# A change to a kernel

A Trainium2 kernel in raw Bass for eight cores. Each change is traced through the code before it is run; then its result is given, and at the end why.

## The inputs

From the reference program:

~~~python
D_MODEL = 1024
BATCH = 1
SEQ = 1024
DEPTH = 1
CHUNK = 64
Q_BLOCK = 128
HEAD_DIM = D_MODEL // 16
N_HEADS_DIFF = D_MODEL // 256
N_HEADS_SB = D_MODEL // 128
DIFF_QK_WIDTH = N_HEADS_DIFF * 2 * HEAD_DIM
DIFF_V_WIDTH = N_HEADS_DIFF * 2 * HEAD_DIM
SB_WIDTH = N_HEADS_SB * HEAD_DIM
N_BRANCHES = 2
IN_WIDTH = 2 * DIFF_QK_WIDTH + DIFF_V_WIDTH + 3 * SB_WIDTH + N_BRANCHES * D_MODEL
D_FF = ((8 * D_MODEL // 3 + 255) // 256) * 256
CONV_WIDTH = 3
N_BUCKETS = 32
MAX_DISTANCE = 128
NORM_EPS = 1e-6
kernel_name = "hybrid_diff_stickbreak_convffn_block"
_drawn_inputs = setup_inputs
def setup_inputs(seed: int = 0) -> dict:
    key = jax.random.key(seed)
    ks = jax.random.split(key, 20)
    f32 = jnp.float32
    nrm = lambda k, shape, s: jax.random.normal(k, shape, f32) * s
    return {
        "x": nrm(ks[0], (BATCH, SEQ, D_MODEL), 1.0),
        "norm_mix_g": 1.0 + nrm(ks[1], (DEPTH, D_MODEL), 0.02),
        "w_in": nrm(ks[2], (DEPTH, D_MODEL, IN_WIDTH), D_MODEL ** -0.5),
        "diff_lambda_q1": nrm(ks[3], (DEPTH, HEAD_DIM), 0.1),
        "diff_lambda_k1": nrm(ks[4], (DEPTH, HEAD_DIM), 0.1),
        "diff_lambda_q2": nrm(ks[5], (DEPTH, HEAD_DIM), 0.1),
        "diff_lambda_k2": nrm(ks[6], (DEPTH, HEAD_DIM), 0.1),
        "diff_subln_g": 1.0 + nrm(ks[7], (DEPTH, 2 * HEAD_DIM), 0.02),
        "rel_bias": nrm(ks[8], (N_BUCKETS, N_HEADS_DIFF), 0.5),
        "w_branch_diff": nrm(ks[9], (DEPTH, DIFF_V_WIDTH, D_MODEL), DIFF_V_WIDTH ** -0.5),
        "w_branch_sb": nrm(ks[10], (DEPTH, SB_WIDTH, D_MODEL), SB_WIDTH ** -0.5),
        "w_out": nrm(ks[11], (DEPTH, D_MODEL, D_MODEL), D_MODEL ** -0.5),
        "norm_ffn_g": 1.0 + nrm(ks[12], (DEPTH, D_MODEL), 0.02),
        "w_ffn_up": nrm(ks[13], (DEPTH, D_MODEL, 2 * D_FF), D_MODEL ** -0.5),
        "ffn_conv_w": nrm(ks[14], (DEPTH, CONV_WIDTH, D_FF), CONV_WIDTH ** -0.5),
        "ffn_conv_b": nrm(ks[15], (DEPTH, D_FF), 0.02),
        "w_ffn_down": nrm(ks[16], (DEPTH, D_FF, D_MODEL), D_FF ** -0.5),
        "norm_final_g": 1.0 + nrm(ks[17], (D_MODEL,), 0.02),
    }
def setup_inputs(seed=0):
    import zlib
    import numpy as np
    out = dict(_drawn_inputs(seed))
    spreads = {}
    factors = {'norm_mix_g': 2.876,
     'diff_lambda_q1': 4.769,
     'diff_lambda_k1': 3.463,
     'diff_lambda_q2': 8.0,
     'diff_subln_g': 6.245,
     'norm_ffn_g': 4.03,
     'ffn_conv_b': 5.586,
     'norm_final_g': 2.871}
    for name, (base, spread) in spreads.items():
        noise = np.random.default_rng([zlib.crc32(name.encode()), seed]).standard_normal(out[name].shape)
        drawn = base * np.exp(spread * noise) if base else spread * noise
        out[name] = __import__('jax').numpy.asarray(drawn.astype(out[name].dtype))
    for name, factor in factors.items():
        out[name] = (out[name] * factor).astype(out[name].dtype)
    return out
~~~

## The kernel

This version passes the check below. Parts that the changes do not touch are left out, as marked.

~~~python
from contextlib import ExitStack
import numpy as np
import concourse.bass as bass
from concourse import mybir
CORES = 8
P = 128
D = 1024
S = 1024
KT = D // P
HD = D // 16
OWN = S // CORES
HALO = 2
Q = OWN + HALO
Q0 = S - Q
# ... lines 15 to 22 left out
WIN = 2 * P
# ... lines 24 to 36 left out
def weight_slots():
    s = []
    def k_blocks(fam, a, b):
        s.extend([("K", fam, i) for i in range(a, b)])
    def v_halves(fam, u):
        s.extend([("V", fam, u, h) for h in range(2)])
# ... lines 43 to 51 stand in the diff
    k_blocks("d", 3, 4)
    one("Q", "d", 3)
    v_halves("d", 1)
    k_blocks("s", 0, 2)
    v_halves("s", 0)
# ... lines 57 to 74 left out
SLOTS = weight_slots()
NS = len(SLOTS)
FIRST_OUT = SLOTS.index(("out", 0))
FIRST_HELD = SLOTS.index(("gate", 2 * KT - HELD))
# ... lines 79 to 85 stand in the diff
    for n in range(NS):
        turn = (n - SHARED) % (RAW_A + RAW_B)
        at.append(n % RAW_A if n < SHARED else (SHARED + turn) % RAW_A if turn < RAW_A else turn)
    for n, b in enumerate(at):
        out.append((b, fills.get(b, 0), last.get(b)))
        fills[b] = fills.get(b, 0) + 1
        last[b] = n
    return out
RAW_AT = raw_places()
def build(nc, t, out):
    ctx = ExitStack()
    def sem(name):
        return ctx.enter_context(nc.semaphore(name))
    def sbuf(stack, name, shape, dtype=f32):
        return stack.enter_context(nc.sbuf_tensor(name, shape, dtype))
    with ctx:
        PS = ctx.enter_context(nc.psum_tensor("PS", [P, 8, 512], f32))
        RA = sbuf(ctx, "RA", [P, RAW_A, 1024])
        WA = sbuf(ctx, "WA", [P, PAIRS, 2, 1024], f32r)
        ident = sbuf(ctx, "ident", [P, P])
        ones = sbuf(ctx, "ones", [P, P])
# ... lines 107 to 116 left out
        keep, g_ffn, g_sub, conv_b, far = (col[n] for n in ("keep", "g_ffn", "g_sub", "conv_b", "far"))
        conv_w = col["conv_w"].rearrange("p (d f) -> p d f", d=3)
        far_h = col["far_h"][0:HROWS, :]
        g_mix = sbuf(ctx, "g_mix", [P, KT])
# ... lines 121 to 126 stand in the diff
        lam = sbuf(ctx, "lam", [P, 1])
        sign = sbuf(ctx, "sign", [P, 1])
        mx2 = sbuf(ctx, "mx2", [P, 2, 2])
        nmax = sbuf(ctx, "nmax", [P, 2])
        esum = sbuf(ctx, "esum", [P, 2])
# ... lines 132 to 139 left out
        HT = sbuf(one, "HT", [P, 2, KT, S], f32r)
        two = ExitStack()
# ... lines 142 to 145 left out
        QZ = sbuf(three, "QZ", [P, 2, NH, HROWS], f32r)
        BT = sbuf(three, "BT", [P, NH, WIN])
        BTH = sbuf(three, "BTH", [HROWS, 2, WIN])
# ... lines 149 to 154 stand in the diff
        three = ExitStack()
        QB = sbuf(three, "QB", [P, NPAIR, 2, 2 * Q], f32r)
        ZC = sbuf(three, "ZC", [P, 4, 2 * Q])
        AB = sbuf(three, "AB", [P, 2, 2 * Q])
        WF = sbuf(three, "WF", [P, 3, 2 * Q])
        SPR = sbuf(three, "SPR", [P, 4, 2, 2 * Q], f32r)
        SU = sbuf(three, "SU", [P, 2, NH * Q])
        three.close()
# ... lines 163 to 170 stand in the diff
        two = ExitStack()
        T2 = sbuf(two, "T2", [P, 2, Q])
        MM = sbuf(two, "MM", [P, KT, Q])
        X1 = sbuf(two, "X1", [P, KT, Q])
# ... lines 175 to 190 left out
        RBW = sbuf(one, "RBW", [P, RAW_B, 1024])
        GD = sbuf(one, "GD", [P, KT, Q])
        GS = sbuf(one, "GS", [P, KT, Q])
# ... lines 194 to 206 stand in the diff
        s_lam, s_lame = sem("st_lambda"), sem("st_lambda_exp")
        s_bt, s_z, s_re = sem("st_bias"), sem("st_zeros"), sem("st_real_rstd")
        p_mm, k_hi = sem("pr_products"), sem("pr_keys_hi")
# ... lines 210 to 238 left out
        def raw(n):
            b = RAW_AT[n][0]
            return RA[:, b, :] if b < RAW_A else RBW[:, b - RAW_A, :]
        def pair(n):
            return WA[:, SPLIT.index(n) % PAIRS]
        def w_loaded(n):
            return raw_ld[RAW_AT[n][0]], 16 * (RAW_AT[n][1] + 1)
        def multiplied(n):
            kind, i = SLOTS[n][0], SLOTS[n][-1]
            if kind == "K":
                return p_mm, group_of[n, 1] + 1
            if kind == "V":
                halves = [m for m in range(n + 1) if SLOTS[m][0] == "V" and SLOTS[m][3] == 0]
                return (p_half, len(halves)) if i == 0 else (p_mm, group_of[n, 3] + 1)
            if kind in ("Q", "gate"):
                return p_mm, group_of[n, 0] + 1
            if kind == "diff_out":
                return p_mm, group_of[n, 1] + 1
# ... lines 257 to 267 stand in the diff
            if n in SPLIT:
                return pair(n).rearrange("p h (k c) -> p h k c", k=k)
            return raw(n).rearrange("p (k c) -> p k c", k=k)
        groups, group_of = [], {}
        turn = 0
        for n, s in enumerate(SLOTS[:FIRST_OUT]):
            if s[0] == "K":
                for c in range(2):
                    group_of[n, c] = len(groups)
                    groups.append(("K", s[1], s[2], c, (turn + c) % 4))
                turn += 2
# ... lines 279 to 285 stand in the diff
                    groups.append(("diff_out", None, 2 * s[1] + c, 0, (turn + c) % 4))
                turn += 2
            elif s[0] in ("Q", "gate"):
                group_of[n, 0] = len(groups)
# ... lines 290 to 294 left out
        def read(g):
            values = groups[g][0] == "V"
            return p_evv if values else p_evd, sum(1 for e in groups[:g + 1] if (e[0] == "V") == values)
        def wait_bank(pe, g):
            before = [e for e in range(g) if groups[e][4] == groups[g][4]]
            if before:
                pe.wait_ge(*read(before[-1]))
        def last_group(*key):
            return max(g for g in range(NG) if groups[g][:len(key)] == key)
        steps = []
        late = []
# ... lines 306 to 313 left out
        def project(n, fill):
            kind = SLOTS[n][0]
            done_or_begun = sum(1 for m in SPLIT if m <= n)
            in_reach = sum(1 for m in SPLIT if m < n + RAW_A)
            his, los = split_to(min(done_or_begun + PAIRS - 1, in_reach, SPLIT.index(LAST_VALUE) + 1))
            steps.extend(his)
# ... lines 320 to 326 stand in the diff
                steps.append(("mm", n, part))
                steps.extend([("ev", g) for g in done])
                if fill:
# ... lines 330 to 337 stand in the diff
                    late.append(group_of[n, part])
                elif kind in ("Q", "gate"):
                    late.append(group_of[n, 0])
                elif kind == "diff_out":
# ... lines 342 to 351 left out
        at = {s: [n for n, x in enumerate(SLOTS[:FIRST_OUT]) if x[:2] == s] for s in
              (("K", "d"), ("V", "d"), ("Q", "d"), ("K", "s"), ("V", "s"), ("Q", "s"))}
        n = 0
        def project_to(end, fill=()):
            nonlocal n
            fill = list(fill)
            while n < end:
                project(n, fill)
                n += 1
            for x in fill:
# ... lines 362 to 368 stand in the diff
        project_to(at["Q", "s"][0], diff_pair(1))
        project_to(at["K", "s"][2])
        order = [("sb", s) for s in range(-4, NT + 2)]
# ... lines 372 to 392 left out
        def stream_halves(*more):
            nonlocal n
            first, count = n, len(more) // 2
# ... lines 396 to 435 left out
        def bank(b, w=512):
            return PS[:, b, 0:w]
        def two_banks(b):
            return PS[:, b:b + 2, :].rearrange("p a s -> p (a s)")
# ... lines 440 to 455 left out
        with nc.Block() as block:
            @block.sync
            def _(sp):
                def x_load(k):
                    sp.dma_start(XT[:, k, :], t["xt"][k]).then_inc(x_ld[k], 16)
                def w_load(n):
                    if RAW_AT[n][2] is not None:
                        sp.wait_ge(*raw_free(RAW_AT[n][2]))
# ... lines 464 to 480 stand in the diff
                sp.dma_start(PR[0:HROWS, 1, 0:WIN], t["win_mask_h"]).then_inc(bt_ld, 16)
                for n in range(4, NS):
                    w_load(n)
                    if SLOTS[n] == ("a", 3):
                        sp.wait_ge(b_av, NT)
                        sp.dma_start(GF[:, :], t["norm_final_g"].rearrange("(a n) -> a n", a=1)
                                     .to_broadcast((P, D))).then_inc(gf_ld, 16)
                for c in (1, 0):
                    at = slice(c * 512, (c + 1) * 512)
                    sp.wait_ge(o_y[c], 1)
                    sp.dma_start(out[:, at], ZR[:, at]).then_inc(o_st, 16)
                sp.wait_ge(o_st, 2 * 16)
# ... lines 493 to 499 stand in the diff
                    if i >= PAIRS:
# ... lines 501 to 534 stand in the diff
                        act.wait_ge(p_mm, g + 1)
                        if fam == "d":
                            act.wait_ge(p_sc, 2 * i + part + 1)
                        else:
                            act.wait_ge(d_ex, [6, 6, 12, 12][i])
                        act.activation(KB[i][:, 0, part * 512:(part + 1) * 512], bank(b),
                                       ACT.Copy).then_inc(k_hi, 1)
                    elif kind == "V":
# ... lines 543 to 547 left out
                        for x in range(2):
                            k = 2 * part + x
                            last = act.activation(VB[i][:, k, :], PS[:, b, x * 256:(x + 1) * 256], ACT.Copy,
                                                  scale=rr[:, 2, k:k + 1])
                        last.then_inc(p_evv, 1)
                    elif kind == "Q":
                        act.wait_ge(*read(g))
                        if fam == "d":
                            act.activation(QD[:, i, 0, :], QF[:, i % 2, :], ACT.Copy).then_inc(q_hi, 2)
                        else:
                            act.wait_ge(s_z, 1)
                            for r in range(2):
                                act.activation(QB[64 * r:64 * r + 64, i, 0, r * Q:(r + 1) * Q],
                                               QF[64 * r:64 * r + 64, i % 2, :], ACT.Copy).then_inc(q_hi, 1)
                def score(i, n):
# ... lines 563 to 567 left out
                    act.activation(PR[0:rows, n, :], two_banks(4 + 2 * n)[0:rows, :], ACT.Exp,
                                   bias=nmax[0:rows, n:n + 1],
                                   accum_out=esum[0:rows, n:n + 1]).then_inc(d_ex, 1 if r >= 0 else 2)
                def turn_(i):
                    _, u, r = item(i)
                    if r < 0:
# ... lines 574 to 576 left out
                        act.activation(HS[:, :, :].rearrange("p (a k) c -> p a k c", a=2), halo_cols(MAP),
                                       ACT.Copy).then_inc(d_h2, 1)
# ... lines 579 to 585 left out
                def av(i):
# ... lines 587 to 590 left out
                def subln():
# ... lines 592 to 595 left out
                    for c in range(2):
                        act.activation(SU[:, 1, c * 2 * Q:(c + 1) * 2 * Q], bank(6 + c, 2 * Q), ACT.Ln,
                                       bias=eps[:, 0:1], scale=1.0 / P).then_inc(n_rt, 1)
                    act.wait_ge(n_rt, 2)
                    act.activation(SU[:, 1, :], SU[:, 1, :], ACT.Exp, scale=-0.5).then_inc(n_rc, 1)
                def sb(s):
                    if 0 <= s + 3 < NT and tiles[s + 3][1] < KT - 2:
# ... lines 603 to 606 left out
                        act.activation(ZC[:, x % 4, :], bank(4 + x % 2, 2 * Q), ACT.Copy,
                                       scale=rr[:, 1, tiles[x][1]:tiles[x][1] + 1]).then_inc(b_zc, 1)
# ... lines 609 to 616 left out
                    if 0 <= s + 2 < NT:
                        x = s + 2
                        act.wait_ge(b_e, x + 1)
                        act.activation(AB[:, x % 2, :], AB[:, x % 2, :], ACT.Ln, bias=1.0).then_inc(b_ln, 1)
                def y_last():
                    act.wait_ge(b_av, NT)
                    act.activation(Y[0:64, NH + NPAIR - 1, :], PS[0:64, 7, 0:Q], ACT.Copy).then_inc(b_yl, 1)
                def sigmoid():
                    act.wait_ge(*read(NG - 1))
                    for gates in (GD, GS):
                        act.activation(gates[:, :, :], gates[:, :, :], ACT.Sigmoid).then_inc(m_sg, 1)
                def norm_x(b):
                    act.wait_ge(o_x, b + 1)
                    act.activation(H2[:, b, :], X1[:, b, :], ACT.Copy, scale=g_ffn[:, b:b + 1]).then_inc(r_h, 1)
                    act.activation(X1S[:, b, :], X1[:, b, :], ACT.Square).then_inc(r_sq, 1)
                def norm2():
                    act.preload_act_table_set("natural_log_exp_and_others")
                    act.wait_ge(r_ss, 1)
                    act.activation(RS[:, 0, :], bank(6, Q), ACT.Ln, bias=eps[:, 0:1], scale=1.0 / D).then_inc(r_rt, 1)
                    act.wait_ge(r_rt, 1)
                    act.activation(RS[:, 1, :], RS[:, 0, :], ACT.Exp, scale=-0.5).then_inc(r_rc, 1)
                def conv(f):
# ... lines 639 to 641 left out
                    act.activation(FC[:, f % 2, :], FA[:, f % 2, HALO:Q], ACT.Identity,
                                   scale=conv_w[:, 2, f:f + 1], bias=conv_b[:, f:f + 1]).then_inc(f_c0, 1)
                def gelu(f):
# ... lines 645 to 649 left out
                    act.activation(GH[:, f % 4, 0, :], FP[:, f % 2, :], ACT.Copy).then_inc(f_h, 1)
                def final():
                    act.preload_act_table_set("natural_log_exp_and_others")
                    for c in range(2):
                        act.wait_ge(o_z, c + 1)
                        act.activation(junk[:, :], ZR[:, c * 512:(c + 1) * 512], ACT.Square,
                                       accum_out=ssq[:, c:c + 1]).then_inc(o_sq, 1)
                        act.wait_ge(o_sq, c + 1)
                    act.wait_ge(o_su, 1)
                    act.activation(ssq[:, 3:4], ssq[:, 2:3], ACT.Ln, bias=eps[:, 0:1], scale=1.0 / D).then_inc(o_rt, 1)
                    act.wait_ge(o_rt, 1)
                    act.activation(ssq[:, 0:1], ssq[:, 3:4], ACT.Exp, scale=-0.5).then_inc(o_rs, 1)
                    act.wait_ge(o_rs, 1)
                    act.wait_ge(o_g, 1)
                    act.activation(ZR[:, 512:1024], ZG, ACT.Copy, scale=ssq[:, 0:1]).then_inc(o_y[1], 1)
# ... lines 665 to 691 stand in the diff
                                      ALU.mult).then_inc(s_lam, 1)
# ... lines 693 to 698 stand in the diff
                    dve.scalar_tensor_tensor(lam[:, :], lam_e[:, 0:1], LAMBDA_INIT, lam_e[:, 1:2],
                                             ALU.add, ALU.subtract).then_inc(s_lam, 1)
                    dve.wait_ge(s_lam, 3)
                    dve.tensor_scalar(sign[MAP:2 * MAP, :], lam[MAP:2 * MAP, :], -1.0, None,
                                      ALU.mult).then_inc(s_lam, 1)
                    dve.tensor_scalar(g_sub_s[:, :], g_sub[:, :], 1.0 - LAMBDA_INIT, None, ALU.mult).then_inc(s_lam, 1)
                    dve.wait_ge(bt_ld, 4 * 16)
                    for h in range(NH):
                        dve.scalar_tensor_tensor(BT[:, h, :], BT[:, h, :], far[:, h:h + 1], PR[:, 0, 0:WIN],
                                                 ALU.subtract, ALU.add).then_inc(s_bt, 1)
                    for u in range(2):
                        dve.scalar_tensor_tensor(BTH[:, u, :], BTH[:, u, :], far_h[:, u:u + 1],
                                                 PR[0:HROWS, 1, 0:WIN], ALU.subtract, ALU.add).then_inc(s_bt, 1)
                def ev(g):
                    kind, fam, i, part, b = groups[g]
                    at = slice(part * 512, (part + 1) * 512)
# ... lines 715 to 717 left out
                    if kind == "K":
                        if fam == "d":
                            if g == 0:
                                dve.wait_ge(s_rb, 1)
                            dve.tensor_tensor(bank(b), bank(b), RB[:, at], ALU.mult).then_inc(p_sc, 1)
                        dve.wait_ge(k_hi, sum(1 for e in groups[:g + 1] if e[0] == "K"))
                        dve.tensor_tensor(KB[i][:, 1, at], bank(b), KB[i][:, 0, at].bitcast(f32),
                                          ALU.subtract).then_inc(p_evd, 1)
                    elif kind == "Q":
                        if (fam, i) == ("d", 0):
                            dve.wait_ge(s_rb, 2)
                        dve.scalar_tensor_tensor(QF[:, i % 2, :], bank(b, Q), SCALE, RBQ[:, :],
                                                 ALU.mult, ALU.mult).then_inc(p_evd, 1)
                        if fam == "d":
                            dve.wait_ge(q_hi, 2 * i + 2)
                            dve.tensor_tensor(QD[:, i, 1, :], QF[:, i % 2, :], QD[:, i, 0, :].bitcast(f32),
                                              ALU.subtract).then_inc(q_lo, 1)
# ... lines 735 to 740 left out
                        for r in range(2 if fam == "s" else 0):
                            rows, at = slice(64 * r, 64 * r + 64), slice(r * Q, (r + 1) * Q)
# ... lines 743 to 750 left out
                def score(i, n):
# ... lines 752 to 762 left out
                    for c, (part, bias) in enumerate(((far_z, far_pad), (z[:, S - WIN:], win))):
                        dve.tensor_tensor_reduce(part, part, bias, 1.0, 3 * NEG, ALU.add, ALU.max,
                                                 accum_out=mx2[0:rows, n, c:c + 1]).then_inc(d_m, 1 if r >= 0 else 2)
# ... lines 766 to 791 left out
                def turn_(i):
# ... lines 793 to 811 left out
                def sb(s):
# ... lines 813 to 859 left out
                def merge(i):
                    at = slice(2 * i, 2 * i + 2)
# ... lines 862 to 877 left out
                def read_a(f):
# ... lines 879 to 882 left out
                    dve.tensor_tensor(FA[:, f % 2, :], bank(2 * (f % 2), Q), RS[:, 1, :], ALU.mult).then_inc(f_as, 1)
                def conv(f):
                    a, c = FA[:, f % 2, :], FC[:, f % 2, :]
                    dve.wait_ge(f_c0, f + 1)
                    dve.scalar_tensor_tensor(c, a[:, 1:1 + OWN], conv_w[:, 1, f:f + 1], c,
                                             ALU.mult, ALU.add).then_inc(f_c1, 1)
                    dve.wait_ge(f_c1, f + 1)
                    dve.scalar_tensor_tensor(c, a[:, 0:OWN], conv_w[:, 0, f:f + 1], c,
                                             ALU.mult, ALU.add).then_inc(f_c2, 1)
                def read_b(f):
# ... lines 893 to 895 left out
                    dve.tensor_tensor(FB[:, f % 2, :], bank(2 * (f % 2) + 1, OWN), RS[:, 1, HALO:Q],
                                      ALU.mult).then_inc(f_bs, 1)
                def gelu(f):
# ... lines 899 to 903 left out
                    dve.tensor_tensor(FP[:, f % 2, :], FC[:, f % 2, :], FB[:, f % 2, :], ALU.mult).then_inc(f_p, 1)
                    dve.wait_ge(f_h, f + 1)
                    dve.tensor_tensor(GH[:, f % 4, 1, :], FP[:, f % 2, :], GH[:, f % 4, 0, :].bitcast(f32),
                                      ALU.subtract).then_inc(f_l, 1)
                def rows():
                    dve.wait_ge(x_tr, 2)
                    dve.tensor_copy(XR[:, :], two_banks(6)).then_inc(x_rd, 1)
                def final():
                    dve.wait_ge(gf_ld, 16)
                    dve.wait_ge(x_rd, 1)
                    for c in range(2):
                        at = slice(c * 512, (c + 1) * 512)
                        dve.wait_ge(f_o, c + 1)
                        dve.tensor_tensor(ZR[:, at], bank(4 + c), XR[:, at], ALU.add).then_inc(o_z, 1)
                    dve.wait_ge(o_sq, 2)
                    dve.tensor_tensor(ssq[:, 2:3], ssq[:, 0:1], ssq[:, 1:2], ALU.add).then_inc(o_su, 1)
                    dve.wait_ge(o_rs, 1)
                    dve.scalar_tensor_tensor(ZR[:, 0:512], ZR[:, 0:512], ssq[:, 0:1], GF[:, 0:512],
                                             ALU.mult, ALU.mult).then_inc(o_y[0], 1)
                run = {"ev": ev, "score": score, "turn": turn_, "scales": scales, "bias": bias,
                       "sub_y": sub_y, "sb": sb, "y_last": y_last, "sigmoid": sigmoid,
# ... lines 925 to 931 stand in the diff
            def _(pool):
                pool.memset(ones[:, :], 1.0).then_inc(s_mem, 1)
                pool.memset(eps[:, :], EPS).then_inc(s_mem, 1)
                pool.memset(sign[:, :], 1.0).then_inc(s_mem, 1)
                pool.memset(ident[:, :], 0.0).then_inc(s_mem, 1)
                pool.memset(tri[:, :], 1.0).then_inc(s_mem, 1)
                pool.memset(QZ[:, :, :, :].rearrange("p a h c -> p (a h c)").bitcast(f32), 0.0).then_inc(s_mem, 1)
                pool.wait_ge(s_mem, 6)
                pool.affine_select(out=ident[:, :], in_=ident[:, :], compare_op=ALU.not_equal, fill=1.0,
                                   base=0, pattern=[[-1, P]], channel_multiplier=1).then_inc(s_mem, 1)
# ... lines 942 to 945 left out
                for k in range(KT):
                    pool.tensor_scalar(HQ[:, k, :], XO[:, k, :], g_mix[:, k:k + 1], None, ALU.mult).then_inc(h_q, 1)
# ... lines 948 to 951 left out
                def av(i):
# ... lines 953 to 957 left out
                    pool.tensor_copy(AT[:, :, 0:HALO], HA[:, :, HALO * r:HALO * r + HALO]).then_inc(d_hc, 1)
                def final():
# ... lines 960 to 962 left out
                    pool.tensor_tensor(ZG, ZR[:, 512:1024], GF[:, 512:1024], ALU.mult).then_inc(o_g, 1)
                run = {"zero_q": zero_q, "final": final}
                for step in steps:
                    if step[0] == "turn" and item(step[1])[2] >= 0:
                        av(step[1])
                    elif step[0] in run:
                        run[step[0]](*step[1:])
            @block.tensor
            def _(pe):
# ... lines 972 to 1014 stand in the diff
                    if part == 0:
                        wait_weights(pe, n)
                    if kind == "K":
                        c, kh = divmod(part, 2)
# ... lines 1019 to 1028 left out
                            last.then_inc(p_mm, 1)
                    elif kind == "V":
                        kh = s[3]
                        g = group_of[n, part]
# ... lines 1033 to 1038 stand in the diff
                                for i, j in ((0, 0), (0, 1), (1, 0)):
                                    last = pe.matmul(PS[:, groups[g][4], x * 256:(x + 1) * 256],
                                                     HT[:, j, 4 * kh + k, kt * P:(kt + 1) * P], w[:, i, k, :],
                                                     start=kh == 0 and x == 0 and k == 0 and i == j,
# ... lines 1043 to 1057 left out
                    else:
                        g = group_of[n, 0]
                        w = w_view(n, KT)
                        if (kind, s[1], s[-1]) == ("Q", "d", 0):
                            pe.wait_ge(h_q, KT)
                        wait_bank(pe, g)
                        for k in range(KT):
# ... lines 1065 to 1070 stand in the diff
                        pe.wait_ge(d_hs, u + 1)
                    else:
                        pe.wait_ge(d_t0, 2 * u + r + 1)
                        pe.wait_ge(d_t1, 2 * u + r + 1)
                def score(i, n):
                    rows, u, r = item(i)
                    m = 2 * i + n
                    at = slice(64 * n, 64 * n + 64)
                    if i in (0, 3) and n == 0:
                        pe.wait_ge(q_lo, 2 * (2 * u + 2))
                        pe.wait_ge(*read(last_group("K", "d", 2 * u + 1)))
# ... lines 1082 to 1089 stand in the diff
                            pe.wait_ge(d_y, heads_before(i))
                    for c in range(2):
                        heads = [2 * u + r] if r >= 0 else [2 * u, 2 * u + 1]
                        for h in heads:
# ... lines 1094 to 1107 left out
                def turn_(i):
# ... lines 1109 to 1116 left out
                def av(i):
# ... lines 1118 to 1121 left out
                    pe.wait_ge(*read(last_group("V", "d", u)))
# ... lines 1123 to 1126 left out
                def subln():
# ... lines 1128 to 1132 left out
                def sb(s):
# ... lines 1134 to 1240 left out
                def down(n, f):
                    w = pair(n)
                    wait_weights(pe, n)
                    for c, a, b in ((0, 0, 0), (0, 0, 1), (1, 0, 0), (1, 0, 1), (0, 1, 0), (1, 1, 0)):
                        if c == b == 0:
                            pe.wait_ge((f_h, f_l)[a], f + 1)
                        last = pe.matmul(bank(4 + c), GH[:, f % 4, a, :], w[:, b, c * 512:(c + 1) * 512],
                                         start=f == 0 and a == b, stop=f == NF - 1 and a == 1)
                        if f == NF - 1 and a == 1:
# ... lines 1250 to 1256 stand in the diff
                    if step[0] in run:
                        run[step[0]](*step[1:])
def lay_out_weights(a):
# ... lines 1260 to 1264 left out
    for n, s in enumerate(SLOTS):
        kind = s[0]
# ... lines 1267 to 1274 left out
        elif kind in ("diff_out", "sb_out"):
# ... lines 1276 to 1295 left out
def masks(core):
    first = S - OWN * (core + 1)
    key = np.arange(S)
    row = np.arange(Q0, S)
    pad = np.where(key < first, NEG, 0.0).astype(np.float32)
    strict = np.where((key[:, None] >= row[None, :]) | (key[:, None] < first), NEG, 0.0)
    chunk = np.where((key[None, :] // CHUNK > row[:, None] // CHUNK) | (key[None, :] < first), NEG, 0.0)
    win = chunk[:, S - WIN:].astype(np.float32)
    return {
        "sb_mask": strict[S - WIN:].reshape(2, P, Q).transpose(1, 0, 2).reshape(P, 2 * Q).astype(np.float32),
        "real": (key >= first).astype(np.float32).reshape(KT, P).T,
        "keep": np.full((P, 1), 1.0 if core else 0.0, np.float32),
        "pad": np.broadcast_to(pad[::P], (P, KT)),
        "win_mask": np.ascontiguousarray(win[HALO:]),
        "win_mask_h": halo_rows(np.stack([win[:HALO]] * 2)),
    }
def kernel(**inputs):
# ... lines 1313 to 1315 left out
    index = np.array([[bucket(k - q) for k in range(S - WIN, S)] for q in range(Q0, S)])
# ... lines 1317 to 1329 left out
    small = {
# ... lines 1331 to 1334 left out
        "far": np.broadcast_to(far, (P, NH)),
        "far_h": far_h,
    }
    x = a["x"][0]
# ... lines 1339 to 1345 stand in the diff
        in_maps.append({f"in_{k}": v for k, v in {**shared, **own}.items()})
    nc = bacc.Bacc("TRN2", target_bir_lowering=False, num_devices=CORES)
    tensors = {}
# ... lines 1349 to 1354 left out
~~~

## The check

Each version is built for the chip and then run in the instruction-level simulator with its race detector on. The run must end, and the outputs must be finite and agree with the reference within bounds. A version can fail by a data race, a semaphore race, a deadlock, NaN or inf, wrong values, a read of memory that it has not written, or a refusal by the build. The simulator fills memory that was never written with NaN and refuses most reads of bytes that still belong to an earlier tile.

## Change 1, to the kernel above

~~~diff
--- before.py
+++ after.py
@@ -43,9 +43,8 @@
     def one(*slot):
         s.append(slot)
     k_blocks("d", 0, 2)
+    v_halves("d", 0)
     one("Q", "d", 0)
-    s.append(("V", "d", 0, 0))
-    s.append(("V", "d", 0, 1))
     one("Q", "d", 1)
     k_blocks("d", 2, 3)
     one("Q", "d", 2)
@@ -79,7 +78,8 @@
 LAST_VALUE = SLOTS.index(("V", "s", 1, 1))
 RAW_A, RAW_B, PAIRS = 4, 12, 3
 SHARED = LAST_VALUE + 1
-WARM_UP = 15
+WARM_UP = 14
+EARLY = 2
 SPLIT = [n for n, s in enumerate(SLOTS) if s[0] in ("K", "V", "down")]
 def raw_places():
     at, fills, last, out = [], {}, {}, []
@@ -121,6 +121,7 @@
         g_sub_s = sbuf(ctx, "g_sub_s", [P, 1])
         eps = sbuf(ctx, "eps", [P, 1])
         rr = sbuf(ctx, "rr", [P, 3, KT])
+        xsq = sbuf(ctx, "xsq", [P, KT])
         RBQ = sbuf(ctx, "RBQ", [P, Q])
         lam_s = sbuf(ctx, "lam_s", [P, 2])
         lam_e = sbuf(ctx, "lam_e", [P, 2])
@@ -149,6 +150,7 @@
         RB = sbuf(three, "RB", [P, S])
         PR = sbuf(three, "PR", [P, 2, S])
         AT = sbuf(three, "AT", [P, KT, Q])
+        DG = AT[:, :, 0:P]
         HS = sbuf(three, "HS", [P, KT, 2 * HALO])
         HA = sbuf(three, "HA", [P, KT, 2 * HALO])
         three.close()
@@ -163,8 +165,7 @@
         two.close()
         two = ExitStack()
         XT = sbuf(two, "XT", [P, KT, S])
-        SQX = sbuf(two, "SQX", [P, 2, S])
-        acc = sbuf(two, "acc", [P, S])
+        XRW = sbuf(two, "XRW", [P, 3, D])
         tri = sbuf(two, "tri", [P, P])
         lam_v = sbuf(two, "lam_v", [P, 4, HD])
         two.close()
@@ -194,13 +195,17 @@
         TD = sbuf(one, "TD", [P, KT, Q])
         one.close()
         x_ld = [sem(f"x_loaded{k}") for k in range(KT)]
+        x0_ld = sem("x_second_half_loaded")
+        row_ld = [sem(f"x_rows_loaded{i}") for i in range(3)]
+        e_ld = [sem(f"early_weights_loaded{i}") for i in range(2)]
+        e_hi, e_lo = sem("first_keys_weights_hi"), sem("first_keys_weights_lo")
         g_ld, c_ld, bt_ld = sem("g_mix_loaded"), sem("consts_loaded"), sem("bias_loaded")
         xo_ld, gf_ld = sem("own_x_loaded"), sem("final_g_loaded")
         raw_ld = [sem(f"raw_loaded{i}") for i in range(RAW_A + RAW_B)]
         w_hi, w_lo = sem("weights_hi"), sem("weights_lo")
         p_half, p_sc = sem("pr_half_of_values"), sem("pr_scaled")
         s_mem, s_tri = sem("st_memsets"), sem("st_triangles")
-        s_sq, s_acc, s_sum = sem("st_squares"), sem("st_summed"), sem("st_row_sums")
+        s_sq, s_dg = sem("st_squares"), sem("st_diagonals")
         s_rt, s_rr = sem("st_logarithm"), sem("st_rstd")
         s_bc, s_rb = sem("st_broadcast"), sem("st_rstd_rows")
         h_hi, h_lo, h_q = sem("st_h_hi"), sem("st_h_lo"), sem("st_h_own")
@@ -257,11 +262,13 @@
             if kind == "sb_out":
                 return m_mm, 2 * i + 2
             return {"out": o_mm, "a": f_a, "b": f_b, "down": f_dn}[kind], i + 1
+        def split_done(n):
+            return (e_lo, n + 3) if n < 2 else (w_lo, SPLIT.index(n) - 1)
         def raw_free(n):
-            return (w_lo, SPLIT.index(n) + 1) if n in SPLIT else multiplied(n)
+            return split_done(n) if n in SPLIT else multiplied(n)
         def wait_weights(pe, n):
             if n in SPLIT:
-                pe.wait_ge(w_lo, SPLIT.index(n) + 1)
+                pe.wait_ge(*split_done(n))
             else:
                 pe.wait_ge(*w_loaded(n))
         def w_view(n, k):
@@ -279,7 +286,7 @@
             elif s[0] == "V" and s[3] == 1:
                 for b in range(4):
                     group_of[n, b] = group_of[n - 1, b] = len(groups)
-                    groups.append(("V", s[1], s[2], b, (turn + b) % 4))
+                    groups.append(("V", s[1], s[2], b, 4 + b if s[1:3] == ("d", 0) else (turn + b) % 4))
             elif s[0] == "diff_out":
                 for c in range(2):
                     group_of[n, c] = len(groups)
@@ -320,7 +327,7 @@
             if n == 0:
                 steps.extend(los)
                 los = []
-            parts = 4 if kind in "KV" and n else 1
+            parts = 4 if kind in "KV" and n > 1 else 1
             for part in range(parts):
                 done = list(late)
                 late.clear()
@@ -330,8 +337,8 @@
                     steps.extend(fill.pop(0))
                 if part == 0:
                     steps.extend(los)
-                if n == 0:
-                    late.extend([group_of[n, 0], group_of[n, 1]])
+                if n == 1:
+                    late.extend(range(4))
                 elif kind == "K" and part % 2:
                     late.append(group_of[n, part // 2])
                 elif kind == "V" and SLOTS[n][3] == 1:
@@ -362,7 +369,8 @@
                 steps.extend(x)
         project_to(2)
         steps.append(("scales",))
-        project_to(at["V", "d"][0] + 1)
+        project_to(at["V", "d"][0] + 1, [[("rows_rstd",)]])
+        project_to(at["V", "d"][1] + 1)
         steps.append(("bias",))
         project_to(at["K", "d"][2])
         project_to(at["K", "s"][0], [[]] + diff_pair(0))
@@ -464,17 +472,24 @@
                     if RAW_AT[n][0] >= RAW_A and RAW_AT[n][1] == 0:
                         sp.wait_ge(p_mm, LAST_KV)
                     sp.dma_start(raw(n), t["weights"][n]).then_inc(w_loaded(n)[0], 16)
-                x_load(0)
-                w_load(0)
+                def rows_load(k):
+                    if k >= 3:
+                        sp.wait_ge(s_sq, k - 2)
+                    sp.dma_start(XRW[:, k % 3, :], t["x_rows"][k]).then_inc(row_ld[k % 3], 16)
+                sp.dma_start(XT[:, 0, 0:512], t["xt"][0][:, 0:512]).then_inc(x_ld[0], 16)
+                sp.dma_start(XT[:, 0, 512:S], t["xt"][0][:, 512:S]).then_inc(x0_ld, 16)
                 x_load(1)
-                w_load(1)
+                for n in range(2):
+                    sp.dma_start(raw(n)[:, EARLY * P:], t["weights"][n][:, EARLY * P:]).then_inc(w_loaded(n)[0], 16)
                 for k in range(2, KT):
                     x_load(k)
                 w_load(2)
                 w_load(3)
                 sp.dma_start(packed[:, :], t["packed"]).then_inc(c_ld, 16)
+                sp.dma_start(lam_v[:, :, :], t["lambdas"]).then_inc(c_ld, 16)
                 sp.dma_start(XO[:, :, :], t["xt"][:, :, Q0:].rearrange("k p q -> p k q")).then_inc(xo_ld, 16)
-                sp.dma_start(lam_v[:, :, :], t["lambdas"]).then_inc(c_ld, 16)
+                for k in range(KT):
+                    rows_load(k)
                 sp.dma_start(BT[:, :, :], t["rel_win"]).then_inc(bt_ld, 16)
                 sp.dma_start(BTH[:, :, :], t["rel_win_h"]).then_inc(bt_ld, 16)
                 sp.dma_start(PR[:, 0, 0:WIN], t["win_mask"]).then_inc(bt_ld, 16)
@@ -493,7 +508,17 @@
             @block.scalar
             def _(act):
                 act.dma_start(g_mix[:, :], t["norm_mix_g"]).then_inc(g_ld, 16)
+                for n in range(2):
+                    act.dma_start(raw(n)[:, 0:EARLY * P], t["weights"][n][:, 0:EARLY * P]).then_inc(e_ld[n], 16)
                 act.preload_act_table_set("natural_log_exp_and_others")
+                def h_piece(k, at):
+                    act.activation(HT[:, 0, k, at], XT[:, k, at], ACT.Copy, scale=g_mix[:, k:k + 1]).then_inc(h_hi, 1)
+                def early(n):
+                    act.wait_ge(e_ld[n], 16)
+                    act.activation(pair(n)[:, 0, 0:EARLY * P], raw(n)[:, 0:EARLY * P], ACT.Copy).then_inc(e_hi, 1)
+                def rest(n):
+                    act.wait_ge(*w_loaded(n))
+                    act.activation(pair(n)[:, 0, EARLY * P:], raw(n)[:, EARLY * P:], ACT.Copy).then_inc(e_hi, 1)
                 def hi(n):
                     i = SPLIT.index(n)
                     act.wait_ge(*w_loaded(n))
@@ -501,34 +526,37 @@
                         act.wait_ge(*multiplied(SPLIT[i - PAIRS]))
                     act.activation(pair(n)[:, 0, :], raw(n), ACT.Copy).then_inc(w_hi, 1)
                 act.wait_ge(g_ld, 16)
-                for k in range(KT):
+                act.wait_ge(x_ld[0], 16)
+                h_piece(0, slice(0, 512))
+                early(0)
+                act.wait_ge(x0_ld, 16)
+                h_piece(0, slice(512, S))
+                early(1)
+                for k in range(1, KT):
                     act.wait_ge(x_ld[k], 16)
-                    act.activation(HT[:, 0, k, :], XT[:, k, :], ACT.Copy, scale=g_mix[:, k:k + 1]).then_inc(h_hi, 1)
-                    if k < 2:
-                        hi(k)
-                    if k >= 3:
-                        act.wait_ge(s_acc, k - 2)
-                    if k == 0:
-                        act.activation(acc[:, :], XT[:, k, :], ACT.Square).then_inc(s_sq, 1)
-                    else:
-                        act.activation(SQX[:, k % 2, :], XT[:, k, :], ACT.Square).then_inc(s_sq, 1)
+                    h_piece(k, slice(0, S))
+                    if k == 1:
+                        rest(0)
+                        rest(1)
                 hi(SPLIT[2])
                 act.wait_ge(s_tri, 1)
                 act.activation(suffix[:, :], tri[:, :], ACT.Copy).then_inc(s_tri, 1)
                 act.activation(prefix[:, :], tri[:, :], ACT.Copy, scale=-1.0, bias=1.0).then_inc(s_tri, 1)
-                act.wait_ge(s_bc, 1)
-                act.activation(RB[:, :], two_banks(4), ACT.Ln, bias=eps[:, 0:1], scale=1.0 / D).then_inc(s_rt, 1)
-                act.wait_ge(s_rt, 1)
-                act.activation(RB[:, :], RB[:, :], ACT.Exp, scale=-0.5).then_inc(s_rb, 1)
-                act.wait_ge(s_rb, 1)
-                act.activation(RBQ[:, :], RB[:, Q0:S], ACT.Copy).then_inc(s_rb, 1)
                 def scales():
-                    act.wait_ge(s_sum, 1)
-                    act.activation(rr[:, 0, :], bank(7, KT), ACT.Ln, bias=eps[:, 0:1], scale=1.0 / D).then_inc(s_rt, 1)
-                    act.wait_ge(s_rt, 2)
+                    for k in range(KT):
+                        act.wait_ge(row_ld[k % 3], 16 * (k // 3 + 1))
+                        act.activation(XRW[:, k % 3, :], XRW[:, k % 3, :], ACT.Square,
+                                       accum_out=xsq[:, k:k + 1]).then_inc(s_sq, 1)
+                    act.wait_ge(s_sq, KT)
+                    act.activation(rr[:, 0, :], xsq[:, :], ACT.Ln, bias=eps[:, 0:1], scale=1.0 / D).then_inc(s_rt, 1)
+                    act.wait_ge(s_rt, 1)
                     act.activation(rr[:, 1, :], rr[:, 0, :], ACT.Exp, scale=-0.5).then_inc(s_rr, 1)
                     act.wait_ge(s_lam, 2)
                     act.activation(lam_e[:, :], lam_s[:, :], ACT.Exp).then_inc(s_lame, 1)
+                    act.wait_ge(s_bc, 1)
+                    act.activation(RB[:, :], two_banks(6), ACT.Copy).then_inc(s_rb, 1)
+                    act.wait_ge(s_rb, 1)
+                    act.activation(RBQ[:, :], RB[:, Q0:S], ACT.Copy).then_inc(s_rb, 1)
                 def ev(g):
                     kind, fam, i, part, b = groups[g]
                     if kind == "K":
@@ -665,27 +693,33 @@
                 run = {"ev": ev, "score": score, "turn": turn_, "av": av, "subln": subln, "sb": sb, "scales": scales,
                        "y_last": y_last, "sigmoid": sigmoid, "norm_x": norm_x, "norm2": norm2,
                        "conv": conv, "gelu": gelu, "final": final, "hi": hi}
-                for step in steps[PAIRS:]:
+                for step in [x for x in steps if x[0] != "hi" or SPLIT.index(x[1]) > 2]:
                     if step[0] in run:
                         run[step[0]](*step[1:])
             @block.vector
             def _(dve):
+                def h_piece(k, at, count):
+                    dve.wait_ge(h_hi, count)
+                    dve.scalar_tensor_tensor(HT[:, 1, k, at], XT[:, k, at], g_mix[:, k:k + 1],
+                                             HT[:, 0, k, at].bitcast(f32), ALU.mult, ALU.subtract).then_inc(h_lo, 1)
+                def early(n, at, count):
+                    dve.wait_ge(e_hi, count)
+                    dve.tensor_tensor(pair(n)[:, 1, at], raw(n)[:, at], pair(n)[:, 0, at].bitcast(f32),
+                                      ALU.subtract).then_inc(e_lo, 1)
                 def lo(n):
-                    dve.wait_ge(w_hi, SPLIT.index(n) + 1)
+                    dve.wait_ge(w_hi, SPLIT.index(n) - 1)
                     dve.tensor_tensor(pair(n)[:, 1, :], raw(n), pair(n)[:, 0, :].bitcast(f32),
                                       ALU.subtract).then_inc(w_lo, 1)
                 dve.wait_ge(g_ld, 16)
-                for k in range(KT):
-                    dve.wait_ge(h_hi, k + 1)
-                    dve.scalar_tensor_tensor(HT[:, 1, k, :], XT[:, k, :], g_mix[:, k:k + 1],
-                                             HT[:, 0, k, :].bitcast(f32), ALU.mult, ALU.subtract).then_inc(h_lo, 1)
-                    if k < 2:
-                        lo(k)
-                    if k:
-                        dve.wait_ge(s_sq, k + 1)
-                        if k > 1:
-                            dve.wait_ge(s_acc, k - 1)
-                        dve.tensor_tensor(acc[:, :], acc[:, :], SQX[:, k % 2, :], ALU.add).then_inc(s_acc, 1)
+                h_piece(0, slice(0, 512), 1)
+                early(0, slice(0, EARLY * P), 1)
+                h_piece(0, slice(512, S), 2)
+                early(1, slice(0, EARLY * P), 2)
+                for k in range(1, KT):
+                    h_piece(k, slice(0, S), k + 2)
+                    if k == 1:
+                        early(0, slice(EARLY * P, D), 3)
+                        early(1, slice(EARLY * P, D), 4)
                 def scales():
                     dve.wait_ge(c_ld, 2 * 16)
                     dve.tensor_tensor(lam_v[:, 0:4:2, :], lam_v[:, 0:4:2, :], lam_v[:, 1:4:2, :],
@@ -693,6 +727,10 @@
                     dve.wait_ge(s_lam, 1)
                     dve.tensor_reduce(lam_s[:, :], lam_v[:, 0:4:2, :], AX.X, ALU.add).then_inc(s_lam, 1)
                     dve.wait_ge(s_rr, 1)
+                    dve.wait_ge(s_mem, 7)
+                    dve.tensor_tensor(DG, ident[:, :].rearrange("p (a c) -> p a c", a=1).to_broadcast((P, KT, P)),
+                                      rr[:, 1, :].rearrange("p (k a) -> p k a", a=1).to_broadcast((P, KT, P)),
+                                      ALU.mult).then_inc(s_dg, 1)
                     dve.tensor_tensor(rr[:, 2, :], rr[:, 1, :], real, ALU.mult).then_inc(s_re, 1)
                 def bias():
                     dve.wait_ge(s_lame, 1)
@@ -925,7 +963,7 @@
                        "merge": merge, "add_x": add_x, "norm2": norm2,
                        "read_a": read_a, "conv": conv, "read_b": read_b, "gelu": gelu, "rows": rows,
                        "final": final, "lo": lo}
-                for step in [x for x in steps if x[0] != "lo" or SPLIT.index(x[1]) >= 2]:
+                for step in [x for x in steps if x[0] != "lo" or SPLIT.index(x[1]) > 1]:
                     if step[0] in run:
                         run[step[0]](*step[1:])
             @block.gpsimd
@@ -972,43 +1010,37 @@
                 pe.wait_ge(s_mem, 1)
                 for _ in range(WARM_UP):
                     pe.matmul(bank(4, P), ones[:, :], ones[:, :], start=True, stop=True)
-                def scales_on_rows():
-                    pe.wait_ge(s_acc, KT - 1)
+                def rows_rstd():
+                    pe.wait_ge(s_dg, 1)
                     for c in range(2):
-                        last = pe.matmul(bank(4 + c), ones[:, :], acc[:, c * 512:(c + 1) * 512],
-                                         start=True, stop=True)
+                        last = pe.matmul(bank(6 + c), ones[:, :], DG[:, 4 * c:4 * c + 4, :], start=True, stop=True)
                     last.then_inc(s_bc, 1)
-                def scales_by_key():
-                    for k in range(KT):
-                        last = pe.matmul(PS[:, 7, k:k + 1], acc[:, k * P:(k + 1) * P], ones[:, 0:1],
-                                         start=True, stop=True)
-                    last.then_inc(s_sum, 1)
                 def first_keys(n, k):
-                    if n == 0:
-                        pe.wait_ge(h_lo, k + 1)
-                    if k == 0:
-                        wait_weights(pe, n)
                     w = w_view(n, KT)
                     for c in range(2):
-                        for i, j in ((0, 0), (0, 1), (1, 0)):
+                        h_at = k + 2 if k else c + 1
+                        for i, j in ((0, 0), (1, 0), (0, 1)):
+                            if (i, j) == (0, 0):
+                                pe.wait_ge(h_hi, h_at)
+                                if k in (0, EARLY):
+                                    pe.wait_ge(e_hi, n + 1 + (2 if k else 0))
+                            elif i:
+                                if k in (0, EARLY):
+                                    pe.wait_ge(e_lo, n + 1 + (2 if k else 0))
+                            else:
+                                pe.wait_ge(h_lo, h_at)
                             last = pe.matmul(bank(groups[2 * n + c][4]), w[:, i, k, :],
                                              HT[:, j, k, c * 512:(c + 1) * 512],
-                                             start=k == 0 and i == j, stop=k == KT - 1 and i == 1)
+                                             start=k == 0 and i == j, stop=k == KT - 1 and j == 1)
                         if k == KT - 1:
                             last.then_inc(p_mm, 1)
                 def mm(n, part):
                     s = SLOTS[n]
                     kind = s[0]
                     if n == 0:
-                        for j in range(KT + 2):
-                            if j >= 2:
-                                first_keys(1, j - 2)
-                            if j == KT - 1:
-                                scales_on_rows()
-                            if j == KT:
-                                scales_by_key()
-                            if j < KT:
-                                first_keys(0, j)
+                        for k in range(KT):
+                            first_keys(0, k)
+                            first_keys(1, k)
                         return
                     if n == 1:
                         return
@@ -1033,6 +1065,8 @@
                         w = w_view(n, 4)
                         if kh == 0:
                             wait_bank(pe, g)
+                            if (s[1], s[2], part) == ("d", 0, 2):
+                                pe.wait_ge(s_rb, 1)
                         for x in range(2):
                             kt = 2 * part + x
                             for k in range(4):
@@ -1065,6 +1099,7 @@
                             last = pe.matmul(bank(groups[g][4], Q), w[:, k, :], HQ[:, k, :],
                                              start=k == 0, stop=k == KT - 1)
                         last.then_inc(p_mm, 1)
+                at_v0 = SLOTS.index(("V", "d", 0, 1))
                 def wait_turned(i):
                     _, u, r = item(i)
                     if r < 0:
@@ -1082,8 +1117,7 @@
                     if i and n == 0:
                         wait_turned(i - 1)
                     if i == 0 and n == 0:
-                        pe.wait_ge(s_rb, 1)
-                        pe.wait_ge(s_rr, 1)
+                        pe.wait_ge(*read(group_of[at_v0, 3]))
                     if n == 1 and i:
                         pe.wait_ge(d_ex, m - 1)
                         if heads_before(i):
@@ -1250,7 +1284,7 @@
                             last.then_inc(f_o, 1)
                     if f < NF - 1:
                         last.then_inc(f_dn, 1)
-                run = {"mm": mm, "score": score, "turn": turn_, "av": av, "subln": subln, "sb": sb,
+                run = {"mm": mm, "rows_rstd": rows_rstd, "score": score, "turn": turn_, "av": av, "subln": subln, "sb": sb,
                        "sb_out": sb_out, "out": out_, "norm2": norm2, "a": up_a, "b": up_b, "rows": rows,
                        "down": down}
                 for step in steps:
@@ -1339,7 +1373,8 @@
     in_maps = []
     for c in range(CORES):
         rotated = np.roll(x, S - OWN * (c + 1), axis=0)
-        own = {"xt": np.ascontiguousarray(rotated.T).reshape(KT, P, S), **masks(c)}
+        own = {"xt": np.ascontiguousarray(rotated.T).reshape(KT, P, S),
+               "x_rows": np.ascontiguousarray(rotated).reshape(KT, P, D), **masks(c)}
         parts = {**small, **own}
         own["packed"] = np.concatenate([parts[name] for name, _ in PACK], axis=1)
         own = {k: v for k, v in own.items() if k not in dict(PACK)}
~~~

### Trace

**Step 1. The hunks.**
- Slots: now K d0, K d1, V d00, V d01, Q d0, Q d1, K d2, Q d2, K d3, Q d3.
- `WARM_UP` 14, `EARLY` 2.
- New `xsq` [P,8]. `DG` is a view of `AT`. `XRW` [P,3,1024] replaces `SQX` and `acc`.
- Semaphores `x0_ld`, `row_ld`, `e_ld`, `e_hi`, `e_lo`, `s_dg` are added; `s_acc`, `s_sum` go.
- `split_done` replaces the `w_lo` counts. V d0 uses banks 4 to 7.
- Slot 1 has one part; the evacuations of groups 0 to 3 follow it; step `rows_rstd` is new.
- SP: split x and weight loads, row loads, `lam_v` earlier.
- ACT and DVE: prologues in pieces, and squares summed by row in `scales`.
- PE: `rows_rstd`, a new `first_keys`, a wait before V part 2, another wait in `score`.
- Host: `x_rows`.

**Step 2. Prologue counts.** ACT raises `h_hi` for x0 first half (1), x0 second half (2), then k=1 (3) up to k=7 (9). DVE asks for 1, 2 and `k + 2`, the same. `e_hi` rises for early(0), early(1), rest(0), rest(1) as 1 to 4, and DVE asks for 1, 2, 3, 4 in that order. PE at k=0, c=0 asks `h_hi` 1; at c=1, 2; at k=7, 9. For weights it asks n+1 at k=0, and n+3 at k=2. `EARLY * P` = 256 columns cover k=0 and 1 in the `(k c)` view. Each `(1,0)` product waits `e_lo`, each `(0,1)` product waits `h_lo`. ACT's prologue waits on loads and Pool, never on PE, so nothing circles.

**Step 3. Accumulation flags.** The order is (0,0), (1,0), (0,1). Start falls only on k=0 and (0,0); stop on k=7 and j==1, the last product. The groups use banks 0, 1, 2, 3, one each, so no start clears another's bits. `p_mm` rises in order 1, 2 from slot 0 at k=7 and 3, 4 from slot 1, as groups 0 to 3 require.

**Step 4. Does the split ring still count correctly?** SPLIT begins 0, 1, 2, 3, 6, 8. `hi(2)` makes `w_hi` 1 and `lo(2)` waits `SPLIT.index(n) - 1` = 1. `project(0)` emits hi and lo for 0, 1, 2; ACT keeps indices above 2 and runs `hi(SPLIT[2])` by itself; DVE keeps indices above 1, so `lo(2)` runs once. `project(1)` has min(4, 4), giving `hi(3)`, which reuses pair 0 after `p_mm` 2. `lo(3)` waits `w_hi` 2. `project(2)` adds nothing; `project(3)` adds slot 6 at pair 1, after `p_mm` 4. All consistent.

**Step 5. Raw slots.** Slot 4 refills raw 0 after `(e_lo, 3)`, which is DVE's rest(0); early(0) came before it in DVE's FIFO queue, and ACT's reads precede through `e_hi`. Slot 5 waits 4. Slot 6 refills raw 2 after `w_lo` 1, slot 7 raw 3 after `w_lo` 2. `raw_ld[0]` receives 16 from the rest DMA and 16 from slot 4, matching 32; the early DMAs use their own `e_ld`.

**Step 6. Row loads.** k=0, 1, 2 go unguarded. `rows_load(3)` waits `s_sq` 1, and k=7 waits 5, the square of k=4 in slot 1. ACT waits `row_ld[0]` 16, 32, 48 for k=0, 3, 6. The k=3 DMA is issued only after the square of k=0, so no two DMAs in flight share a semaphore. ACT's `hi(3)` before `scales` needs `p_mm` 2, whose x loads SP issued earlier. No deadlock.

**Step 7. Does `XRW` meet another overlay?** It is 12288 bytes; `SQX` plus `acc` was 8192 + 4096. `tri` and `lam_v` keep their places relative to `XT`. Its life is longer, up to the last square. The `KB` and `VB` declarations are left out. ACT writes keys and values in `ev`, after `scales` in its own queue and after the wait `s_sq` KT. DVE's first SBUF write of keys waits `k_hi`, from ACT after `scales`; Q evacuation waits `s_rb` 2. Any such overlap is therefore ordered.

**Step 8. Is `DG` in `AT` free that early?** `AT` was first written much later before. `QZ`, earlier in the same stack, is memset by Pool at the start while x is loading, so it had to lie beyond the XT, `tri`, `lam_v` range; `RB`, `PR`, `AT` are declared after it. BT and PR DMAs hit separate tensors. PE's read ends at `s_bc`, ACT then raises `s_rb`, and DVE waits that in `ev(0)` before any turn. `ident` is complete at `s_mem` 7: six memsets, a wait for 6, then the select.

**Step 9. Values.** `x_rows[k]` partition p is key 128k+p, the layout of `rr[p,k]`. Square with `accum_out` sums 1024 columns; ln and exp(-0.5) follow with `1/D` and `eps`. `DG[p,k,c]` is ident × rr, and ones.T @ DG puts `rr[c,k]` at column 128k+c on every partition, which is what `RB` needs. The moving operand has shape [P,4,128] against an output of 512 columns; the counts agree at 512, both fp32, one bank. The Trainium skill does not say how the builder compares the dimensions, a small open risk. ACT's reads of `rr` written by itself follow `s_rt` and, later, the PE/DVE chain through `s_bc`.

**Step 10. Do ACT, DVE and PE circle in `scales`?** ACT waits `s_lam` 2, which DVE raises before waiting `s_rr`; ACT has raised `s_rr` by then. DVE raises `s_dg`; PE runs mm(2,0), needing `w_lo` 1 (already before `scales` on DVE), then `rows_rstd`; ACT wakes on `s_bc`. PE mm(2,1) goes to bank 5, and mm(2,2) waits `s_rb` 1. This closes without a cycle.

**Step 11. PSUM.** Warm-up touches bank 4, before V part 0 on the same queue. `rows_rstd` fills banks 6 and 7; V parts 2 and 3 overwrite them after `s_rb` 1, which ACT's Copy of both banks raises. Scores use 4 to 7 and wait `read(group_of[at_v0, 3])`, group 7, `p_evv` 4: all four V reads. The removed `s_rb` and `s_rr` waits guarded banks 4, 5 and 7, now covered. Group 8 (Q d0) is in bank 0 and waits the read of group 0. `p_mm` 5 to 8 come from V's second half, 9 from Q.

**Step 12. Other moved parts.** `lam_v` and `packed` both land before `c_ld` 32. `bias` waits for BT loads that SP issues after the row loads, whose waits ACT satisfies in `scales`. Space grows by `xsq`, 32 bytes; semaphores by seven, with the total not formable from what is printed.

**Step 13. Weighing.** No fault follows from the printed lines. The riskiest new access is PE's V part 2 into bank 6 while ACT copies the row scales, closed by `pe.wait_ge(s_rb, 1)`; next is `DG` in `AT`, which rests on the stack order. What remains is unseen lines that might count `h_lo` or `w_lo`, and the builder's view of the 3-D operand. The forecast is that it passes.

Verdict before the run: it passes the check (chance of passing: 84 in 100).

### Result

The version passed the check. It also gave the right result on a Trainium2 chip.

## Why change 1 passed

A near version deadlocked:

~~~text
DeadlockException: Deadlock detected!
simulate(): machine quiescent with 51 timeline(s) still parked — deadlock:
  core 0 I-1199: parked on SemWait { wait: SyncWait { sync_type: semaphore, id: 148, ant_name: Some("st_rstd_rows"), wait_mode: sem_ge_imm, wait_value: Some(1), wait_reg: None }, receive_overhead_ns: 7 }
  core 0 I-2502: parked on SemWait { wait: SyncWait { sync_type: semaphore, id: 176, ant_name: Some("d_halo_sum"), wait_mode: sem_ge_imm, wait_value: Some(1), wait_reg: None }, receive_overhead_ns: 35 }
[cut]
~~~

From that version to this one:

~~~diff
--- before.py
+++ after.py
@@ -328,5 +328,5 @@
                 steps.extend(los)
                 los = []
-            parts = 4 if kind in "KV" and n else 1
+            parts = 4 if kind in "KV" and n > 1 else 1
             for part in range(parts):
                 done = list(late)
@@ -338,6 +338,6 @@
                 if part == 0:
                     steps.extend(los)
-                if n == 0:
-                    late.extend([group_of[n, 0], group_of[n, 1]])
+                if n == 1:
+                    late.extend(range(4))
                 elif kind == "K" and part % 2:
                     late.append(group_of[n, part // 2])
~~~

The place that could most easily break is the order of `("scales",)` against the first evacuation. The change moves the writes of `RB` and `s_rb` into ACT's `scales`. `ev(0)` needs them: DVE runs `dve.wait_ge(s_rb, 1)` before it raises `p_sc`, and ACT's `ev(0)` waits `p_sc` 1.

The near version gave slot 1 four parts and put groups 0 and 1 in `late` at `n == 0`. So `ev(0)` came out after `("mm", 1, 0)`, inside `project_to(2)` and ahead of `steps.append(("scales",))`. ACT stood at `p_sc`, never reached `scales`, and never raised `s_rb`. The message's wait on "st_rstd_rows" for 1 is likely DVE's in `ev(0)`: ACT's own such wait lies inside `scales`, and PE would stop earlier, at `s_dg`. The "d_halo_sum" wait is likely downstream.

Here `n > 1` gives slot 1 one part, and `late.extend(range(4))` at `n == 1` holds groups 0 to 3 until slot 2, after `scales`. ACT raises `s_rr`, DVE `s_dg`, PE `s_bc` through `rows_rstd`, ACT `s_rb`; only then does either engine need it for `ev(0)`. PE sends just `mm(2, 0)` first, into bank 4.

The rule comes from the code: each engine runs its steps in list order. The message fits it.

The trace in hindsight. The forecast was right. Step 10 decided it: it followed `s_rr`, `s_dg`, `s_bc` and `s_rb` round without a cycle. Step 7 placed ACT's `ev` after `scales`, but no step tested the `p_sc` wait of `ev(0)` against `s_rb`, which is the knot that deadlocked the near version, so the main risk was closed only in part. In step 2 the `e_lo` wait is written only at k=0 and k=2, for each slot and half, and covers the products between by queue order. Step 7, step 8 (stack order) and step 11 (Q d0 in bank 0) rested partly on left-out lines. The result settles that the build took `DG` as a 3-D moving operand, that the space and semaphores sufficed, and that no unseen line miscounted `h_lo` or `w_lo` in a way the check finds.

To carry over. When a signal's producer moves from a prologue into a step of a shared list, check on every engine that no earlier step's wait for it holds back the producing step, directly or through another engine.
